# A change to a kernel

A Trainium2 kernel in raw Bass. Each change is traced through the code before it is run; then its result is given, and at the end why.

## The inputs

From the reference program:

~~~python
D_MODEL = 1024
BATCH = 1
SEQ = 512
DEPTH = 1
GRID_W = 64
CTX_LEN = 256
N_MIX_GROUPS = 4
D_GROUP = D_MODEL // N_MIX_GROUPS
D_MIX = N_MIX_GROUPS * D_GROUP
A_HEADS = 4
A_QK = 32
A_V = D_GROUP // A_HEADS
Q_BLOCK = 128
ROPE_BASE = 10000.0
B_HEADS = 4
B_DIM = D_GROUP // B_HEADS
WIN_R = 8
WIN_C = 16
POOL_SIZES = (2, 4, 8, 16)
POOL_CH = D_GROUP // len(POOL_SIZES)
HY_CH = D_GROUP
HY_ORDER = 2
HY_SHORT = 3
HY_BANDS = 16
HY_EMB = 1 + 2 * HY_BANDS
HY_HIDDEN = 64
HY_SIN_FREQ = 1.0
HY_MIN_DECAY = math.log(1e-2) / 1.5
HY_MAX_DECAY = math.log(1e-2) / 0.3
D_IN = 2 * A_HEADS * 2 * A_QK + A_HEADS * A_V + 3 * B_HEADS * B_DIM + D_GROUP + (HY_ORDER + 1) * HY_CH
N_EXPERTS = 16
N_EXPERT_GROUPS = 4
TOPK_GROUPS = 1
TOP_K = 2
D_EXPERT = 512
EPS = 1e-6
F32 = jnp.float32
DEPTH_2 = 2
N_META = 16
BLOCK = 128
META_PAD = BLOCK - N_META
RMS_EPS = 1e-6
NEG_INF = -1e30
LRU_WIDTH = D_MODEL // 2
LRU_HEADS = 8
LRU_BLOCK_W = LRU_WIDTH // LRU_HEADS
CONV_W = 4
LRU_C = 8.0
def setup_inputs(seed=0):
    out = dict(first_inputs(seed))
    for name, value in second_inputs(seed + 1).items():
        if name != "x":
            out[name + "_2"] = value
    return out
def setup_inputs(seed=0):
    import zlib
    import numpy as np
    out = dict(_drawn_inputs(seed))
    spreads = {}
    factors = {'a_lambda': 8.0,
     'b_rpb': 8.0,
     'mix_norm_ab_2': 3.708,
     'lru_b_a_2': 44.077,
     'lru_b_i_2': 32.54,
     'q_norm_2': 8.0,
     'k_norm_2': 8.0,
     'attn_sinks_2': 200.0,
     'mix_norm_ret_2': 75.863,
     'lru_conv_b_2': 4.927,
     'ffn_norm_2': 8.0}
    for name, (base, spread) in spreads.items():
        noise = np.random.default_rng([zlib.crc32(name.encode()), seed]).standard_normal(out[name].shape)
        drawn = base * np.exp(spread * noise) if base else spread * noise
        out[name] = jnp.asarray(drawn.astype(out[name].dtype))
    for name, factor in factors.items():
        out[name] = (out[name] * factor).astype(out[name].dtype)
    return out
~~~

## The kernel

This version passes the check below. Parts that the changes do not touch are left out, as marked.

~~~python
import math
from contextlib import ExitStack
import concourse.bass as bass
from concourse import mybir
ALU = mybir.AluOpType
ACT = mybir.ActivationFunctionType
AX_X = mybir.AxisListType.X
F32 = mybir.dt.float32
U32 = mybir.dt.uint32
I32 = mybir.dt.int32
P = 128
D = 1024
KT = D // P
S = 512
C = 256
META = 16
T2 = META + S
HALF2 = T2 // 2
NKEY = C + S
ST = S // P
NKT = NKEY // P
GRID = 64
WIN_R, WIN_C = 8, 16
HEADS = 4
DH = 64
# ... lines 26 to 30 left out
LAM_INIT = 0.8 - 0.6 * math.exp(0.0)
# ... lines 32 to 37 left out
RING = 12
TILE = 1024
# ... lines 40 to 54 left out
START, N_TILES = {}, 0
for _name, _n in STREAM:
    START[_name] = N_TILES
# ... lines 58 to 70 left out
    at, out = 0, {}
# ... lines 72 to 76 left out
    def __init__(self, banks, order, after, released, order_step=0, free_step=0):
        self.bank, self.banks, self.order, self.after, self.released = banks[0], banks, order, after, released
# ... lines 79 to 81 left out
        self.order = 0
        self.releases = [0] * 8
        self.last = [None] * 8
        self.turn = 0
    def take(self, *banks):
        after = sorted({self.last[b] for b in banks if self.last[b] is not None})
        first = banks[0]
        self.releases[first] += 1
        p = Product(banks, self.order, after, self.releases[first])
        for b in banks:
            self.last[b] = (first, self.releases[first])
        self.order += 1
        return p
    def many(self, n, banks=tuple(range(8))):
        out = []
        for _ in range(n):
# ... lines 98 to 105 left out
        for bank in set(pattern):
# ... lines 107 to 109 left out
    def settle(self):
        waits = sorted({x for x in self.last if x is not None})
        self.last = [(b, self.releases[b]) if self.releases[b] else None for b in range(8)]
        self.turn = 0
        return waits
# ... lines 115 to 123 left out
        self.turn = 0
# ... lines 125 to 135 left out
def plan():
# ... lines 137 to 147 left out
        r["hy_f", o] = b.many(4)
        r["hy_i", o] = b.many(2)
# ... lines 150 to 171 stand in the diff
    r["rank"], = b.many(1)
    r["slots"], = b.many(1)
    r["before_jobs"] = b.settle()
# ... lines 175 to 191 left out
    for n, halves in ((0, 2), (1, 1)):
# ... lines 193 to 197 left out
        if n == 0:
# ... lines 199 to 204 left out
            heads = [[b.take(seven_banks(j)[i]) for j in range(2)] for i in (P1, P2)]
            tails = [[b.take(x) for x in seven_banks(j)[P6:]] for j in range(2)]
# ... lines 207 to 213 stand in the diff
    if t == 0:
        return [(0, 0, META)]
# ... lines 216 to 220 left out
def swa_chunks(t):
# ... lines 222 to 224 left out
    if t >= 2:
        chunks += [(META + P, P, t)]
# ... lines 227 to 238 stand in the diff
    c_off, c_n = offsets(CONST)
    f_off, f_n = offsets(FILTER)
    with ExitStack() as ctx:
        def sb(name, *shape):
            return ctx.enter_context(nc.sbuf_tensor(name, [P, *shape], F32))
        def sem(name):
            return ctx.enter_context(nc.semaphore(name))
        ring = sb("ring", RING, TILE)
        x = sb("residual", KT, T2)
        h_flat = sb("normed", KT * NKEY)
        mix = sb("mixed", KT, T2)
# ... lines 250 to 252 left out
        tiny = sb("tiny", 640)
        arena = sb("arena", 23552)
        ps = ctx.enter_context(nc.psum_tensor("products", [P, 8, 512], F32))
        h1 = h_flat[:, :].rearrange("p (k t) -> p k t", k=KT)
        h2 = h_flat[:, 0:KT * T2].rearrange("p (k t) -> p k t", k=KT)
        def par(name):
            o, n = s_off[name]
            return small[:, o:o + n]
# ... lines 261 to 263 left out
        def piece(of, at, *shape):
            n = math.prod(shape)
            v = of[:, at:at + n]
            if len(shape) == 2:
                v = v.rearrange("p (a b) -> p a b", a=shape[0])
            if len(shape) == 3:
                v = v.rearrange("p (a b c) -> p a b c", a=shape[0], b=shape[1])
            if len(shape) == 4:
                v = v.rearrange("p (a b c e) -> p a b c e", a=shape[0], b=shape[1], c=shape[2])
            return v
        ident, ones, head_ones = con("ident"), con("ones"), con("head_ones")
        eps = tiny[:, 0:1]
        silu_c = piece(tiny, 2, KT, 2)
        mod1 = piece(tiny, 18, 16, 2)
        gain1 = piece(tiny, 50, KT, 2)
        mod2 = tiny[:, 66:98]
# ... lines 280 to 282 left out
        neg_lam = tiny[:, 180:181]
        sub_g = tiny[:, 181:182]
        neg_max = piece(tiny, 182, 2, 4)
        row_sum = piece(tiny, 190, 2, 4)
        row_inv = piece(tiny, 198, 2, 4)
# ... lines 288 to 292 left out
        sink_e = piece(tiny, 264, 2, 4)
        lane = tiny[:, 288:416]
        result_no = tiny[:, 416:424]
# ... lines 296 to 301 stand in the diff
        acc1 = piece(arena, 4096, 2, 2, TILE)
        sq_c = piece(arena, 15352, KT, C)
# ... lines 304 to 321 left out
        bias = piece(arena, 17656, HEADS, 15, GRID)
        rope_a = piece(arena, 21496, 2, S)
        pool_inv = piece(arena, 22520, 2, S)
        pool_w = piece(arena, 17400, 2, P)
        aq = piece(arena, 0, 2, S)
        ak = piece(arena, 1024, 2, NKEY)
# ... lines 328 to 340 stand in the diff
        sq_a = piece(arena, 0, KT, T2)
        rows = piece(arena, 0, ST, D)
# ... lines 343 to 348 left out
        both = piece(arena, 0, ST, D)
# ... lines 350 to 404 left out
        out_t = [piece(arena, 8192 + 2048 * i, 8, S // 2) for i in range(3)]
        out_sums = [piece(arena, 14880, 4, TILE), piece(mix_flat, 0, 4, TILE)]
# ... lines 407 to 412 stand in the diff
        act_step = sem("act_step")
# ... lines 414 to 419 left out
        silu_ready = sem("silu_c_ready")
        squares = sem("squares_ready")
        squares_summed = sem("squares_summed")
        rstd_ready = sem("rstd_ready")
        scaled = sem("h_scaled")
        h_ready = sem("h_ready")
# ... lines 426 to 434 stand in the diff
        rows_stored, places, gather_set, result_set = (sem(n) for n in (
            "token_rows_stored", "places_ready", "gather_indices_set", "result_indices_set"))
        e_landed = [sem(f"expert_tile_in_{i}") for i in range(RING)]
# ... lines 438 to 440 left out
        silu_out, hid_ready = sem("silu_ready"), sem("hidden_ready")
# ... lines 442 to 458 left out
        def bank(p, n=512):
            return ps[:, p.bank, 0:n]
        def wide(p, n):
            return ps[:, p.bank:p.bank + len(p.banks), :].rearrange("p b n -> p (b n)")[:, 0:n]
        def plus(value, step, it):
            return value + it * step if it is not None and step else value
        def ready(eng, p, it=None):
            eng.wait_ge(done, plus(p.order + 1, p.order_step, it))
        def read(eng, p, it=None):
            eng.wait_ge(bank_free[p.bank], plus(p.released, p.free_step, it))
        def read_last(eng, p, turns):
            eng.wait_ge(bank_free[p.bank], p.released + p.free_step * (turns - 1))
        def bcast(ap, axis, n):
            a = ap.unsqueeze(axis)
            shape = list(a.shape)
            shape[axis] = n
            return a.to_broadcast(shape)
# ... lines 476 to 481 left out
        class Steps:
            def __init__(self, eng, step):
                self.eng, self.step, self.n, self.it, self.per = eng, step, 0, None, 0
            def link(self, ins):
                ins.then_inc(self.step, 1)
                self.n += 1
                self.eng.wait_ge(self.step, plus(self.n, self.per, self.it))
# ... lines 489 to 495 left out
        def _(sp):
            mod1_end = START["mod1"] + 16
# ... lines 498 to 512 stand in the diff
                turns = (last - first) // RING
                if turns:
# ... lines 515 to 522 stand in the diff
            before = START["ab"]
            for n in range(RING):
                if n == 3:
                    sp.wait_ge(filter_rest_in, 16)
# ... lines 527 to 531 left out
            for t in range(ST):
                read(sp, r["rows"][2 * t])
                read(sp, r["rows"][2 * t + 1])
                sp.dma_start(token_rows[t * P:(t + 1) * P, :], rows[:, t, :]).then_inc(rows_stored, 16)
            sp.wait_ge(jobs_ready, 1)
# ... lines 537 to 553 left out
            for n in range(before, before + RING):
                sp.dma_start(ring[:, n % RING, :], d["weights"][n]).then_inc(landed[n % RING], 16)
# ... lines 556 to 558 left out
        def _(pool):
# ... lines 560 to 566 left out
            for to, name in ((bias, "bias"), (rope_a, "rope_a"), (pool_inv, "pool_inv"), (pool_w, "pool_w")):
# ... lines 568 to 573 stand in the diff
                pool.wait_ge(passed, before)
# ... lines 575 to 614 left out
        def _(pe):
            made = [0]
            tile_no = [0]
            def fill(p, it=None):
                for b, v in p.after:
                    pe.wait_ge(bank_free[b], plus(v, p.free_step, it))
            def finish(p, ins):
                assert p.order == made[0], (p.order, made[0])
                made[0] += 1
                ins.then_inc(done, 1)
# ... lines 625 to 630 left out
            def begin(ins):
                ins.then_inc(begun, 1)
# ... lines 633 to 776 left out
            def token_major(p, acts, w, n_tok, last, it=None):
                fill(p, it)
                for k in range(KT):
                    m = pe.matmul(ps[0:n_tok, p.bank, :], acts(k), w[k // 2][:, k % 2, :], start=(k == 0), stop=(k == KT - 1))
                    if last and k % 2 == 0:
# ... lines 782 to 846 stand in the diff
                summed_square(sq_a, [r["ms_2"]], [(0, S)], 1)
# ... lines 848 to 887 left out
                def turn():
                    for k in range(KT):
                        m = pe.transpose(ps[:, 2 + k // 4, (k % 4) * P:(k % 4 + 1) * P], job_in[:, k * P:(k + 1) * P], ident)
                        if k % 4 == 3:
                            m.then_inc(e_done, 1)
# ... lines 893 to 969 left out
                def scores(i):
                    t, a = GROUPS[i]
                    q0, nq = swa_queries(t)
                    p = r["swa_s", i]
                    fill(p)
                    for hh in range(4):
                        j, kv = 2 * a + hh // 2, hh % 2
                        o = DH * kv
                        for col, key, n in swa_keys(t):
                            m = pe.matmul(ps[0:nq, hh, col:col + n], qk[o:o + DH, j, q0:q0 + nq], qk[o:o + DH, 4, key:key + n],
                                          start=True, stop=True)
                    finish(p, m)
# ... lines 982 to 1200 left out
        def _(act):
# ... lines 1202 to 1207 left out
            def root(p_list, pieces, out):
                for p, (at, n) in zip(p_list, pieces):
                    ready(act, p)
                    act.activation(out[:, at:at + n], bank(p, n), ACT.Ln, bias=eps).then_inc(bank_free[p.bank], 1)
                for p, (at, n) in zip(p_list, pieces):
                    read(act, p)
                    act.activation(out[:, at:at + n], out[:, at:at + n], ACT.Exp, scale=-0.5).then_inc(rstd_ready, 1)
            def copy(p, out, src, scale=1.0, it=None):
                ready(act, p, it)
                act.activation(out, src, ACT.Copy, scale=scale).then_inc(bank_free[p.bank], 1)
# ... lines 1218 to 1261 left out
            def projections():
                scale = 32 ** -0.5
# ... lines 1264 to 1276 left out
                for t in range(NKT):
                    copy(r["v"][t], vals[:, t], bank(r["v"][t]).rearrange("p (a c) -> p a c", a=2))
# ... lines 1279 to 1301 stand in the diff
                act.wait_ge(mod2_ready, 1)
                for k in range(KT):
                    act.wait_ge(scaled, 2 * KT + k + 1)
                    act.activation(h2[:, k, 0:S], h2[:, k, 0:S], ACT.Identity, bias=mod2[:, 8 + k:9 + k]).then_inc(h_ready, 1)
                read(act, r["router"])
                act.activation(rt[1], rt[0], ACT.Exp).then_inc(route_exp, 1)
                for i, p in enumerate(r["rows"]):
                    copy(p, rows[:, i // 2, (i % 2) * 512:(i % 2 + 1) * 512], bank(p))
            def experts():
                act.wait_ge(jobs_ready, 1)
                n_jobs = act.value_load(n_jobs_i[0:1, 0:1], min_val=MIN_JOBS, max_val=MAX_JOBS)
                def turned(at, it):
                    for h in range(2):
                        act.wait_ge(e_done, plus(at + h, 5, it))
                        act.activation(job_t[:, 4 * h:4 * h + 4], ps[:, 2 + h, :].rearrange("p (k t) -> p k t", k=4), ACT.Copy)\
                           .then_inc(job_turned, 1)
# ... lines 1318 to 1470 left out
        def _(dve):
# ... lines 1472 to 1474 left out
            ts = dve.tensor_scalar
            stt = dve.scalar_tensor_tensor
            def add_square(sq, k, base, w):
                dve.wait_ge(squares, base + k + 1)
                if k > 0:
                    ins = tt_(sq[:, 0, 0:w], sq[:, 0, 0:w], sq[:, k, 0:w], ALU.add)
                    if k == KT - 1:
                        ins.then_inc(squares_summed, 1)
                    else:
                        link(ins)
            def norm(gain, src, dst, n, rs, sem_, root):
                dve.wait_ge(rstd_ready, ROOTS[root])
                for k in range(KT):
                    stt(dst[:, k, 0:n], src[:, k, 0:n], gain[:, k:k + 1], rs, ALU.mult, ALU.mult).then_inc(sem_, 1)
# ... lines 1489 to 1501 stand in the diff
                            if last_v:
                                dve.wait_ge(mod_read, i)
                            else:
                                dve.wait_ge(dve_step, first_sum[0])
                            ins = stt(acc, w, silu_c[:, k, v:v + 1], acc, ALU.mult, ALU.add)
                        if last_v:
                            ins.then_inc(mod_read, 1)
                        else:
# ... lines 1510 to 1515 stand in the diff
                dve.wait_ge(small_in, 16)
                dve.wait_ge(silu_ready, 1)
                for i, p in enumerate((r["f_h1"], r["f_h2"])):
# ... lines 1519 to 1523 left out
                    ts(a, bank(p)[0:64], b[0:64], None, ALU.add).then_inc(bank_free[p.bank], 1)
# ... lines 1525 to 1600 left out
            def projections():
# ... lines 1602 to 1605 left out
                for i in range(4):
                    p = r["rope"][i]
                    to = aq[:, i] if i < 2 else ak[:, i - 2, C:]
# ... lines 1609 to 1613 left out
                    dve.wait_ge(roped, i + 1)
# ... lines 1615 to 1621 left out
                for i in range(2):
                    for g in range(2):
                        w = 2 << (2 * i + g)
                        o = DH * g
                        mean = pool_s[2 * i + g][o:o + DH, i, 8 - w // 2:8 - w // 2 + S]
# ... lines 1627 to 1643 stand in the diff
                al = par("a_lambda").rearrange("p (v c) -> p v c", v=4)
# ... lines 1645 to 1693 stand in the diff
                tt_(mod2, ps[:, p.bank, 0:32], par("ada_b")[:, 16:48], ALU.add).then_inc(bank_free[p.bank], 1)
                read(dve, p)
                stt(gain2, mod2[:, 16:24], 1.0, par("norm2_g"), ALU.add, ALU.mult).then_inc(mod2_ready, 1)
                dve.wait_ge(mod2_ready, 1)
                for i, p in enumerate(r["w_out"]):
                    ready(dve, p)
                    xi = x[:, i, META:T2]
                    stt(xi, bank(p), mod2[:, i:i + 1], xi, ALU.mult, ALU.add).then_inc(bank_free[p.bank], 1)
# ... lines 1702 to 1874 left out
                def maxima(i):
                    t, a = GROUPS[i]
                    nq, (col, _, n) = swa_queries(t)[1], swa_keys(t)[-1]
                    mc, mw = SWA_MASKS.get(t, (0, col + n))
                    p = r["swa_s", i]
                    ready(dve, p)
                    s = ps[0:nq, 0:4, 0:col + n]
                    link(tt_(s, s, bcast(swa_mask[0:nq, mc:mc + mw], 1, 4), ALU.add))
                    nm = neg_max[0:nq, i % 2]
                    link(dve.tensor_reduce(nm, s, AX_X, ALU.max, negate=True))
                    link(tt_(nm, nm, neg_sink[0:nq, 4 * a:4 * a + 4], ALU.min))
                    tt_(sink_d[0:nq, i % 2], nm, neg_sink[0:nq, 4 * a:4 * a + 4], ALU.subtract).then_inc(swa_max, 1)
                def take_o(i):
                    t, a = GROUPS[i]
                    q0, nq = swa_queries(t)
                    p = r["swa_o", i]
                    ready(dve, p)
                    dve.tensor_copy(mix[:, 4 + 2 * a:6 + 2 * a, q0:q0 + nq],
                                    ps[:, p.bank, 0:2 * P].rearrange("p (j q) -> p j q", j=2)[:, :, 0:nq]).then_inc(bank_free[p.bank], 1)
# ... lines 1894 to 2215 left out
    head_ones = np.kron(np.eye(2), np.ones((DH, DH)))
# ... lines 2217 to 2223 left out
    earlier = (i[:, None] < i[None, :]).astype(f)
    out["const"] = np.concatenate([np.eye(P), ones, head_ones, swap_a, swap_q, win, falling, earlier], 1)
    inv = 10000.0 ** (-np.arange(8, dtype=f) / 8)
# ... lines 2227 to 2233 left out
    inv = 500000.0 ** (-np.arange(8, dtype=f) / 8)
    a = t[None, :] * inv[r % 8][:, None]
    on = (r < 16)[:, None]
    out["rope_q"] = np.stack([np.where(on, np.cos(a), 1.0), np.where(on, np.where(r < 8, -1, 1)[:, None] * np.sin(a), 0.0)], 1)
    inv = 10000.0 ** (-np.arange(P, dtype=f) / P)
# ... lines 2239 to 2260 left out
    inv = []
    for w in (2, 4, 8, 16):
        inv.append(1.0 / (np.clip(t + w // 2, 0, S) - np.clip(t - w // 2, 0, S)))
    inv = np.repeat(np.stack(inv), DH, 0).reshape(2, P, S).transpose(1, 0, 2)
    out["pool_inv"] = inv
    return {k: np.ascontiguousarray(v, dtype=np.float32) for k, v in out.items()}
def lay_out(x, c, ctx, c_ctx, norm1_g, norm2_g, ada_w, ada_b, w_in, w_out, a_lambda, a_subln_g, b_rpb,
# ... lines 2268 to 2283 left out
    def tiles(w):
        w = np.asarray(w)
        kk, m = w.shape
        return w.reshape(kk // P, P, m // P, P).transpose(2, 1, 0, 3).reshape(m // P, P, kk)
# ... lines 2288 to 2303 left out
    w_in0, w_out0, ada0 = (np.asarray(w)[0] for w in (w_in, w_out, ada_w))
    ada = ada0.reshape(KT, P, 6, TILE).transpose(2, 0, 1, 3).reshape(6 * KT, P, TILE)
# ... lines 2306 to 2312 left out
    ab = np.asarray(ab_w_in_2)[0]
    q_heads = np.array([4 * kv + j for j in range(4) for kv in range(2)])
    q_cols = (q_heads[:, None] * DH + np.arange(DH)).ravel()
    ab_tiles = np.concatenate([tiles(ab[:, 0:1024]), tiles(ab[:, 1024:1536][:, q_cols]), tiles(ab[:, 1536:1664])])
    ab_v = tiles(ab[:, 1664:1792])
# ... lines 2318 to 2333 left out
    for h in range(RET_HEADS):
        heads += [moving(ret[:, 2048 + h * 512:2560 + h * 512]), tiles(ret[:, h * 256:h * 256 + 256]),
                  tiles(ret[:, 1024 + h * 256:1280 + h * 256]), tiles(ret[:, 4096 + h * 512:4608 + h * 512])]
# ... lines 2337 to 2343 stand in the diff
        assert parts[name].shape == (n, P, TILE), (name, parts[name].shape)
    weights = np.concatenate([parts[name] for name, _ in STREAM], 0)
    small = {
# ... lines 2347 to 2349 left out
        "subln_g": np.tile(np.asarray(a_subln_g).reshape(DH, 1), (2, 1)), "pool_scale": rows(pool_scale),
# ... lines 2351 to 2364 left out
    wide = np.pad(rpb, ((0, 0), (1, 1), (GRID - WIN_C, GRID - WIN_C)))
# ... lines 2366 to 2368 left out
    bias = np.concatenate([picked[:, :, 1:16], picked[:, :, 0:15]], 0)
# ... lines 2370 to 2374 left out
    def feature_major(v):
        v = np.asarray(v)
        return v.reshape(-1, KT, P).transpose(2, 1, 0)
# ... lines 2378 to 2398 left out
~~~

## The check

Each version is built for the chip and then run in the instruction-level simulator with its race detector on. The run must end, and the outputs must be finite and agree with the reference within bounds. A version can fail by a data race, a semaphore race, a deadlock, NaN or inf, wrong values, a read of memory that it has not written, or a refusal by the build. The simulator fills memory that was never written with NaN and refuses most reads of bytes that still belong to an earlier tile.

## Change 1, to the kernel above

~~~diff
--- before.py
+++ after.py
@@ -150,22 +150,29 @@
     for name, n in (("aq", 2), ("ak", 4), ("rope", 4), ("bq", 2), ("bk", 4), ("pool", 2), ("v", NKT),
                     ("pool_w", 2)):
         r[name] = b.many(n)
-    r["mod2"] = b.take(7)
-    b.order -= 1
-    pair = 0
-    for i in range(-1, len(UNITS)):
-        if i + 1 < len(UNITS):
-            r["scores", i + 1] = []
-            for _ in range(2 if UNITS[i + 1][0] == "A" else 1):
-                r["scores", i + 1].append(b.take(2 * pair, 2 * pair + 1))
-                pair = 1 - pair
-        if i >= 0:
-            r["T", i] = [b.take(4), b.take(5)]
-            r["PV", i] = b.take(6)
-    r["mod2"].order = b.order
-    b.order += 1
-    r["subln"] = [b.take(4), b.take(5)]
-    r["before_w_out"] = b.settle()
+    def scores(s, kind):
+        if s < len(STEPS):
+            r["scores", s, kind] = b.take(0, 1, 2) if kind == "A" else b.take(3, 4)
+    def turned(s, kind):
+        r["T", s, kind] = [b.take(5), b.take(6)]
+    def weighed(s, kind):
+        if s >= 0:
+            r["PV", s, kind] = b.take(7)
+    scores(0, "A")
+    scores(0, "B")
+    for s in range(len(STEPS)):
+        scores(s + 1, "A")
+        turned(s, "A")
+        weighed(s - 1, "B")
+        scores(s + 1, "B")
+        turned(s, "B")
+        weighed(s, "A")
+        if s in OUT_AT:
+            r["OT", OUT_AT[s]] = [b.take(5), b.take(6)]
+    weighed(len(STEPS) - 1, "B")
+    r["mod2"] = b.take(0)
+    r["OT", ST - 1] = [b.take(5), b.take(6)]
+    b.turn = 1
     r["w_out"] = b.many(8)
     r["ms_2"], r["router"] = b.many(2)
     r["rows"] = b.many(8)
@@ -207,7 +214,8 @@
             r["ret_out"] = [[heads[0][j], heads[1][j], *tails[j]] for j in range(2)]
             r["ret_out"] += [[b.take(x) for x in seven_banks(j)] for j in range(2)]
     return r
-UNITS = [(a, h, t) for a in "AB" for h in range(HEADS) for t in range(ST)]
+STEPS = [(t, h) for t in range(ST) for h in range(HEADS)]
+OUT_AT = {HEADS * t + 5: t for t in range(ST - 1)}
 GROUPS = [(t, a) for t in range(5) for a in range(2)]
 HALVES2 = [(0, HALF2), (HALF2, HALF2)]
 def swa_keys(t):
@@ -227,12 +235,14 @@
     return chunks
 SWA_MASKS = {0: (2 * META + 3 * P, META), 1: (META + 2 * P, META + P)}
 ROOTS, _made = {}, 0
-for _name, _n in (("ms_x", 1), ("ms_c", 1), ("subln", 2), ("ms_2", 1), ("ms_f", 1), ("ms_ab", 2), ("qk_ms", 10),
+for _name, _n in (("ms_x", 1), ("ms_c", 1), ("ms_2", 1), ("ms_f", 1), ("ms_ab", 2), ("qk_ms", 10),
                   (("ffn_ms", 0), 2), ("ms_ret", 2), (("ffn_ms", 1), 1)):
     _made += _n
     ROOTS[_name] = _made
-MIXED_1 = 4
+MIXED_1 = 2
 MIXED_2 = MIXED_1 + 4
+def mod2_tile(j):
+    return 2 * (j % 2) + j // 16, j // 2 % 8
 def two_blocks(nc, d):
     r = plan()
     s_off, s_n = offsets(SMALL)
@@ -296,6 +306,7 @@
         partition = tiny[:, 424:425]
         pool_turn = tiny[:, 426:427]
         unused_row = tiny[:, 425:426]
+        sub_ms, sub_ln, sub_rs = (tiny[:, a:a + HEADS] for a in (428, 432, 436))
         kc = piece(arena, 0, ST, 2, 256)
         ks = piece(arena, 2048, ST, 2, 256)
         dft = piece(arena, 4096, 2, ST, S)
@@ -328,13 +339,14 @@
         bq = piece(arena, 2560, 2, S)
         bk = piece(arena, 3584, 2, NKEY)
         vals = piece(arena, 5120, NKT, 2, 256)
-        o_a = piece(arena, 8192, 2, S)
-        prob = piece(arena, 9216, 2, 2, NKEY)
+        o_tok = piece(arena, 8192, 2, 2, 256)
+        prob_a = piece(arena, 9216, 2, NKEY)
+        prob_b = arena[:, 10752:10752 + NKEY]
         prob_t = piece(arena, 12288, 2, NKT, P)
         raw_a = piece(arena, 13824, 4, S)
-        prob_sq = piece(arena, 13824, 2, S)
-        sub_rs_t = arena[:, 14848:15872]
+        o_sq = arena[:, 13824:13824 + 256]
         acc2 = piece(h_flat, D, 4, TILE)
+        mod_term = h_flat[:, 5 * D:6 * D]
         pool_u = piece(arena, 9216, 2, S + 16)
         pool_s = [piece(arena, 10272 + 1056 * i, 2, S + 16) for i in range(4)]
         pool_y = piece(arena, 9216 + 1056 * 5, 2, S)
@@ -407,6 +419,7 @@
         landed = [sem(f"weights_in_{i}") for i in range(RING)]
         begun = sem("tile_begun")
         mod_read = sem("modulation_tiles_read")
+        mod_scaled, mod_added = sem("pool_modulation_scaled"), sem("pool_modulation_added")
         done = sem("products_done")
         bank_free = [sem(f"bank_free_{i}") for i in range(8)]
         dve_step = sem("dve_step")
@@ -426,9 +439,10 @@
         mod1_ready, mod2_ready = sem("mod1_ready"), sem("mod2_ready")
         conv_ready, spec_ready, z_ready = sem("conv_ready"), sem("spectrum_ready"), sem("z_ready")
         roped, pooled = sem("roped"), sem("pooled")
-        max_ready, exp_ready, prob_ready = sem("max_ready"), sem("exp_ready"), sem("prob_ready")
+        half_scored = sem("bank_of_both_score_halves_written")
+        max_a, max_b, prob_ready, inv_b = sem("max_a"), sem("max_b"), sem("prob_ready"), sem("row_inverse_b")
         bias_set, lam_arg, lam_exp = sem("bias_set"), sem("lam_arg"), sem("lam_exp")
-        sub_sq = sem("o_a_squares")
+        sub_sum, sub_logs, sub_root, sub_done = (sem(n) for n in ("o_a_squares", "o_a_logs", "o_a_roots", "o_a_normed"))
         mixed = sem("mixed_ready")
         route_exp, chosen, jobs_ready = (sem(n) for n in ("router_exp", "experts_chosen", "jobs_ready"))
         passed = sem("waits_passed")
@@ -498,15 +512,16 @@
             mod2, mod2_end = START["mod2"], START["mod2"] + 32
             def read_by(t):
                 if t < mod1_end:
-                    return mod_read, t + 1
+                    return mod_read, t + 1, RING
                 if t < mod2:
-                    return begun, t - mod1_end + 2
+                    return begun, t - mod1_end + 2, RING
                 if t < mod2_end:
-                    return mod_read, 16 + t - mod2 + 1
-                return begun, t - mod1_end - 32 + 3
+                    j = t - mod2
+                    return (mod_added, j // 2 + 1, RING // 2) if j % 2 else (mod_read, 16 + j // 2 + 1, RING // 2)
+                return begun, t - mod1_end - 32 + 3, RING
             def load(n):
                 if n >= RING:
-                    sem_, value = read_by(n - RING)
+                    sem_, value, _ = read_by(n - RING)
                     sp.wait_ge(sem_, value)
                 sp.dma_start(ring[:, n % RING, :], d["weights"][n]).then_inc(landed[n % RING], 16)
             def stream(first, last):
@@ -515,8 +530,8 @@
                     with sp.Fori(0, turns) as it:
                         for s in range(RING):
                             n = first + s
-                            sem_, value = read_by(n - RING)
-                            sp.wait_ge(sem_, it * RING + value)
+                            sem_, value, step = read_by(n - RING)
+                            sp.wait_ge(sem_, it * step + value)
                             sp.dma_start(ring[:, n % RING, :], d["weights"][it * RING + n]).then_inc(landed[n % RING], 16)
                 for n in range(first + turns * RING, last):
                     load(n)
@@ -568,6 +583,20 @@
                 pool.dma_start(to, d[name]).then_inc(att_in, 16)
             ready(pool, r["mod1"])
             pool.dma_start(dft, d["dft_half"]).then_inc(dft_in, 16)
+            pool.wait_ge(silu_ready, 1)
+            ready(pool, r["scores", 0, "A"])
+            for j in range(1, 32, 2):
+                n = START["mod2"] + j
+                part, k = mod2_tile(j)
+                w = ring[:, n % RING, :]
+                pool.wait_ge(landed[n % RING], 16 * (n // RING + 1))
+                if k == 0:
+                    pool.tensor_scalar(acc2[:, part], w, silu_c[:, k, 0:1], None, ALU.mult).then_inc(mod_added, 1)
+                else:
+                    pool.tensor_scalar(mod_term, w, silu_c[:, k, 0:1], None, ALU.mult).then_inc(mod_scaled, 1)
+                    pool.wait_ge(mod_scaled, j // 2 - part + 2)
+                    pool.tensor_tensor(acc2[:, part], acc2[:, part], mod_term, ALU.add).then_inc(mod_added, 1)
+                pool.wait_ge(mod_added, j // 2 + 1)
             pool.wait_ge(jobs_ready, 1)
             n_jobs = pool.value_load(n_jobs_i[0:1, 0:1], min_val=MIN_JOBS, max_val=MAX_JOBS)
             def waited(before):
@@ -782,65 +811,94 @@
                         begin(m)
                 finish(p, m)
             def attentions():
-                def scores(i):
-                    kind, h, t = UNITS[i]
-                    for c, p in enumerate(r["scores", i]):
+                def scores(s, kind):
+                    if s == len(STEPS):
+                        return
+                    t, h = STEPS[s]
+                    p = r["scores", s, kind]
+                    o = 64 * (h % 2)
+                    fill(p)
+                    if kind == "A":
+                        for c, at, key, width in ((0, 0, 0, 512), (1, NKEY, 0, 256), (1, 1024, 256, 512), (0, 512, 512, 256)):
+                            rows_ = slice(o + 32 * c, o + 32 * c + 32)
+                            if at == 512:
+                                pe.wait_ge(half_scored, s + 1)
+                            m = pe.matmul(wide(p, 2 * NKEY)[:, at:at + width], aq[rows_, h // 2, t * P:(t + 1) * P],
+                                          ak[rows_, h // 2, key:key + width], start=True, stop=True)
+                            if s == 0 and at == 0:
+                                begin(m)
+                            if at == NKEY:
+                                m.then_inc(half_scored, 1)
+                    else:
+                        for at, width in ((0, 512), (512, 256)):
+                            m = pe.matmul(wide(p, NKEY)[:, at:at + width], bq[o:o + DH, h // 2, t * P:(t + 1) * P],
+                                          bk[o:o + DH, h // 2, at:at + width], start=True, stop=True)
+                    finish(p, m)
+                def turn(s, kind):
+                    of = prob_a[:, 0] if kind == "A" else prob_b
+                    if kind == "A":
+                        pe.wait_ge(prob_ready, s + 1)
+                    else:
+                        read(pe, r["scores", s, "B"])
+                    for j, p in enumerate(r["T", s, kind]):
                         fill(p)
-                        if kind == "A":
-                            o, n, q, k = 64 * (h % 2) + 32 * c, 32, aq, ak
-                            if i == 0 and c == 0:
-                                pe.wait_ge(roped, 4)
-                                read(pe, r["ak"][3])
-                                read(pe, r["ak"][1])
-                        else:
-                            o, n, q, k = 64 * (h % 2), 64, bq, bk
-                        for at, width in ((0, 512), (512, 256)):
-                            m = pe.matmul(wide(p, NKEY)[:, at:at + width], q[o:o + n, h // 2, t * P:(t + 1) * P],
-                                          k[o:o + n, h // 2, at:at + width], start=True, stop=True)
-                            if i == 0 and c == 0 and at == 0:
-                                begin(m)
+                        for kt in range(4 * j, min(4 * j + 4, NKT)):
+                            m = pe.transpose(ps[:, p.bank, (kt % 4) * P:(kt % 4 + 1) * P], of[:, kt * P:(kt + 1) * P], ident)
                         finish(p, m)
+                def weigh(s, kind):
+                    t, h = STEPS[s]
+                    a = "AB".index(kind)
+                    p = r["PV", s, kind]
+                    fill(p)
+                    for kt in range(NKT):
+                        if kt % 4 == 0:
+                            read(pe, r["T", s, kind][kt // 4])
+                        m = pe.matmul(ps[:, p.bank, 0:DH], prob_t[:, a, kt, :], vals[:, kt, a, h * DH:(h + 1) * DH],
+                                      start=(kt == 0), stop=(kt == NKT - 1))
+                    finish(p, m)
+                def feature_major(t):
+                    pe.wait_ge(sub_done, t + 1)
+                    read(pe, r["PV", HEADS * t + 3, "B"])
+                    for a, p in enumerate(r["OT", t]):
+                        fill(p)
+                        for c in range(2):
+                            m = pe.transpose(ps[:, p.bank, c * P:(c + 1) * P], o_tok[:, t % 2, a, c * P:(c + 1) * P], ident)
+                        finish(p, m)
+                pe.wait_ge(roped, 4)
+                for j in (1, 3):
+                    read(pe, r["ak"][j])
+                scores(0, "A")
                 read(pe, r["bq"][1])
                 for j in range(4):
                     read(pe, r["bk"][j])
+                scores(0, "B")
                 for j in range(NKT):
                     read(pe, r["v"][j])
-                fill(r["mod2"])
-                scores(0)
-                for i, (kind, h, t) in enumerate(UNITS):
-                    if i + 1 < len(UNITS):
-                        scores(i + 1)
-                    pe.wait_ge(prob_ready, i + 1)
-                    for j, p in enumerate(r["T", i]):
-                        fill(p)
-                        for kt in range(4 * j, min(4 * j + 4, NKT)):
-                            m = pe.transpose(ps[:, p.bank, (kt % 4) * P:(kt % 4 + 1) * P], prob[:, i % 2, 0, kt * P:(kt + 1) * P], ident)
-                        finish(p, m)
-                    p = r["PV", i]
-                    fill(p)
-                    o = DH * (h % 2)
-                    for kt in range(NKT):
-                        if kt % 4 == 0:
-                            read(pe, r["T", i][kt // 4])
-                        m = pe.matmul(ps[o:o + DH, p.bank, 0:P], vals[:, kt, 0 if kind == "A" else 1, h * DH:(h + 1) * DH],
-                                      prob_t[:, i % 2, kt, :], start=(kt == 0), stop=(kt == NKT - 1))
-                    finish(p, m)
+                for s in range(len(STEPS)):
+                    scores(s + 1, "A")
+                    turn(s, "A")
+                    if s > 0:
+                        weigh(s - 1, "B")
+                    scores(s + 1, "B")
+                    turn(s, "B")
+                    weigh(s, "A")
+                    if s in OUT_AT:
+                        feature_major(OUT_AT[s])
+                weigh(len(STEPS) - 1, "B")
                 p = r["mod2"]
+                fill(p)
+                pe.wait_ge(mod_read, 16 + 16)
+                pe.wait_ge(mod_added, 16)
                 for i in range(32):
-                    if i % 8 == 0:
-                        pe.wait_ge(mod_read, 16 + i + 8)
                     m = pe.matmul(ps[:, p.bank, i:i + 1], acc2[:, i // 8, (i % 8) * P:(i % 8 + 1) * P], ones[:, 0:1],
                                   start=True, stop=True)
                 finish(p, m)
                 tile_no[0] += 32
-                for c, p in enumerate(r["subln"]):
-                    fill(p)
-                    pe.wait_ge(sub_sq, 1)
-                    finish(p, pe.matmul(bank(p), head_ones, prob_sq[:, c], start=True, stop=True))
+                feature_major(ST - 1)
             def first_out():
-                for b, v in r["before_w_out"]:
-                    pe.wait_ge(bank_free[b], v)
                 pe.wait_ge(mixed, MIXED_1)
+                for p in r["pool_w"] + r["OT", ST - 1]:
+                    read(pe, p)
                 for i in range(8):
                     linear(k8(weights("w_out", i)), mix[:, :, 0:S], [r["w_out"][i]], [(0, S)])
             def router():
@@ -1279,23 +1337,53 @@
             def attentions():
                 act.wait_ge(lam_arg, 1)
                 act.activation(lam_t[:, 66:68], lam_t[:, 64:66], ACT.Exp).then_inc(lam_exp, 1)
-                unit = [0]
-                def exps(i):
-                    for c, p in enumerate(r["scores", i]):
-                        unit[0] += 1
-                        act.wait_ge(max_ready, unit[0])
-                        act.activation(prob[:, i % 2, c], wide(p, NKEY), ACT.Exp, bias=neg_max[:, i % 2, c:c + 1],
-                                       accum_out=row_sum[:, i % 2, c:c + 1]).then_inc(bank_free[p.bank], 1)
-                exps(0)
-                for i in range(len(UNITS)):
-                    for j, p in enumerate(r["T", i]):
+                def exps(s, kind):
+                    if s == len(STEPS):
+                        return
+                    p = r["scores", s, kind]
+                    act.wait_ge(max_a if kind == "A" else max_b, s + 1)
+                    for c in range(2 if kind == "A" else 1):
+                        i = c if kind == "A" else 2
+                        to, of = (prob_a[:, c], wide(p, 2 * NKEY)[:, c * NKEY:(c + 1) * NKEY]) if kind == "A" else (prob_b, wide(p, NKEY))
+                        ins = act.activation(to, of, ACT.Exp, bias=neg_max[:, s % 2, i:i + 1], accum_out=row_sum[:, s % 2, i:i + 1])
+                    ins.then_inc(bank_free[p.bank], 1)
+                def turned(s, kind):
+                    for j, p in enumerate(r["T", s, kind]):
                         n = 4 if j == 0 else 2
-                        copy(p, prob_t[:, i % 2, 4 * j:4 * j + n], bank(p, n * P).rearrange("p (k q) -> p k q", k=n))
-                    if i + 1 < len(UNITS):
-                        exps(i + 1)
-                read(act, r["PV", HEADS * ST - 1])
-                act.activation(prob_sq, o_a, ACT.Square, scale=DH ** -0.5).then_inc(sub_sq, 1)
-                root(r["subln"], [(0, S), (S, S)], sub_rs_t)
+                        copy(p, prob_t[:, "AB".index(kind), 4 * j:4 * j + n], bank(p, n * P).rearrange("p (k q) -> p k q", k=n))
+                def weighed(s, kind):
+                    t, h = STEPS[s]
+                    if kind == "B":
+                        act.wait_ge(inv_b, s + 1)
+                    p = r["PV", s, kind]
+                    copy(p, o_tok[:, t % 2, "AB".index(kind), h * DH:(h + 1) * DH], bank(p, DH),
+                         row_inv[:, s % 2, 0:1] if kind == "A" else row_inv[:, s % 2, 2:3])
+                def roots(t):
+                    act.wait_ge(sub_sum, t + 1)
+                    act.activation(sub_ln, sub_ms, ACT.Ln, bias=eps, scale=1.0 / DH).then_inc(sub_logs, 1)
+                    act.wait_ge(sub_logs, t + 1)
+                    act.activation(sub_rs, sub_ln, ACT.Exp, scale=-0.5).then_inc(sub_root, 1)
+                def feature_major(t):
+                    for a, p in enumerate(r["OT", t]):
+                        copy(p, mix[:, 2 * a:2 * a + 2, t * P:(t + 1) * P], bank(p, 2 * P).rearrange("p (c q) -> p c q", c=2),
+                             sub_g if a == 0 else 1.0)
+                exps(0, "A")
+                exps(0, "B")
+                for s in range(len(STEPS)):
+                    turned(s, "A")
+                    if s > 0:
+                        weighed(s - 1, "B")
+                    exps(s + 1, "A")
+                    turned(s, "B")
+                    exps(s + 1, "B")
+                    weighed(s, "A")
+                    if s % HEADS == 0 and s > 0:
+                        roots(s // HEADS - 1)
+                    if s in OUT_AT:
+                        feature_major(OUT_AT[s])
+                weighed(len(STEPS) - 1, "B")
+                roots(ST - 1)
+                feature_major(ST - 1)
             def router():
                 squares_of(x[:, :, META:T2], sq_a, S, lambda k: read(act, r["w_out"][k]))
                 root([r["ms_2"]], [(0, S)], rstd)
@@ -1489,13 +1577,13 @@
             first_sum = [0]
             def mod_terms(first, last):
                 for i in range(first, last):
-                    n = START["mod1"] + i if i < 16 else START["mod2"] + i - 16
+                    n = START["mod1"] + i
                     w = ring[:, n % RING, :]
                     part, k = i // 8, i % 8
                     dve.wait_ge(landed[n % RING], 16 * (n // RING + 1))
-                    for v in range(2 if i < 16 else 1):
-                        acc = acc1[:, part, v] if i < 16 else acc2[:, part - 2]
-                        last_v = v == 1 or i >= 16
+                    for v in range(2):
+                        acc = acc1[:, part, v]
+                        last_v = v == 1
                         if k == 0:
                             ins = ts(acc, w, silu_c[:, k, v:v + 1], None, ALU.mult)
                         else:
@@ -1510,6 +1598,16 @@
                             ins.then_inc(dve_step, 1)
                             me.n += 1
                             first_sum[0] = me.n
+            def mod2_term(j):
+                n = START["mod2"] + j
+                part, k = mod2_tile(j)
+                w, acc = ring[:, n % RING, :], acc2[:, part]
+                dve.wait_ge(landed[n % RING], 16 * (n // RING + 1))
+                if k == 0:
+                    ts(acc, w, silu_c[:, k, 0:1], None, ALU.mult).then_inc(mod_read, 1)
+                else:
+                    dve.wait_ge(mod_read, 16 + j // 2)
+                    stt(acc, w, silu_c[:, k, 0:1], acc, ALU.mult, ALU.add).then_inc(mod_read, 1)
             def filters():
                 dve.memset(eps, EPS)
                 dve.memset(sin2[64:65], 1.0).then_inc(eps_set, 1)
@@ -1627,17 +1725,12 @@
                         link(tt_(mean, mean, pool_inv[o:o + DH, i], ALU.mult))
                         ins = tt_(pool_y[o:o + DH, i], mean, pool_u[o:o + DH, i, 8:8 + S], ALU.subtract)
                     ins.then_inc(pooled, 1)
-                for i, p in enumerate(r["pool_w"]):
-                    ready(dve, p)
-                    ts(mix[:, 4 + i, 0:S], bank(p), par("pool_scale")[:, i:i + 1], None, ALU.mult).then_inc(bank_free[p.bank], 1)
-            def attentions():
                 link(dve.tensor_tensor_scan(lane, ones, ones, -1.0, ALU.mult, ALU.add))
                 link(dve.tensor_reduce(partition, con("earlier"), AX_X, ALU.add))
                 link(ts(partition, partition, -1.0, float(P - 1), ALU.mult, ALU.add))
                 link(ts(unused_row, partition, float(2 * S + 1), None, ALU.add))
                 link(ts(result_no, lane[:, 0:2 * ST], float(P), 1.0, ALU.mult, ALU.add))
                 link(ts(result_no, result_no, partition, None, ALU.add))
-                ready(dve, r["v"][-1])
                 for h in range(HEADS):
                     ins = tt_(bias[:, h], bias[:, h], bcast(con("win_mask"), 1, 15), ALU.add)
                 link(ins)
@@ -1645,49 +1738,58 @@
                 link(tt_(lam_t[:, 0:64].rearrange("p (a c) -> p a c", a=2), al[:, 0:4:2], al[:, 1:4:2], ALU.mult))
                 dve.tensor_reduce(lam_t[:, 64:66], lam_t[:, 0:64].rearrange("p (a c) -> p a c", a=2), AX_X, ALU.add)\
                     .then_inc(lam_arg, 1)
+                link(ts(sub_g, par("subln_g"), 1.0 - LAM_INIT, None, ALU.mult))
+                for i, p in enumerate(r["pool_w"]):
+                    ready(dve, p)
+                    ts(mix[:, 4 + i, 0:S], bank(p), par("pool_scale")[:, i:i + 1], None, ALU.mult).then_inc(bank_free[p.bank], 1)
+            def attentions():
+                def maxima(s, kind):
+                    if s == len(STEPS):
+                        return
+                    t, h = STEPS[s]
+                    p = r["scores", s, kind]
+                    ready(dve, p)
+                    if kind == "A":
+                        dve.tensor_reduce(neg_max[:, s % 2, 0:2], wide(p, 2 * NKEY).rearrange("p (c k) -> p c k", c=2), AX_X, ALU.max,
+                                          negate=True).then_inc(max_a, 1)
+                    else:
+                        sc = wide(p, NKEY)
+                        b = bias[:, h, 7 - 2 * t:15 - 2 * t, :].rearrange("p a b -> p (a b)")
+                        link(tt_(sc[:, C:NKEY], sc[:, C:NKEY], b, ALU.add))
+                        dve.tensor_reduce(neg_max[:, s % 2, 2:3], sc, AX_X, ALU.max, negate=True).then_inc(max_b, 1)
+                def joined(s):
+                    read(dve, r["scores", s, "A"])
+                    sums, inv = row_sum[:, s % 2], row_inv[:, s % 2]
+                    link(dve.reciprocal(inv[:, 0:2], sums[:, 0:2]))
+                    link(stt(inv[:, 1:2], inv[:, 1:2], neg_lam, sums[:, 0:1], ALU.mult, ALU.mult))
+                    stt(prob_a[:, 0], prob_a[:, 1], inv[:, 1:2], prob_a[:, 0], ALU.mult, ALU.add).then_inc(prob_ready, 1)
+                def head_squares(t):
+                    read(dve, r["PV", HEADS * t + 3, "A"])
+                    of = o_tok[:, t % 2, 0]
+                    link(tt_(o_sq, of, of, ALU.mult))
+                    dve.tensor_reduce(sub_ms, o_sq.rearrange("p (h c) -> p h c", h=HEADS), AX_X, ALU.add).then_inc(sub_sum, 1)
+                def head_norm(t):
+                    dve.wait_ge(sub_root, t + 1)
+                    of = o_tok[:, t % 2, 0].rearrange("p (h c) -> p h c", h=HEADS)
+                    tt_(of, of, bcast(sub_rs, 2, DH), ALU.mult).then_inc(sub_done, 1)
+                maxima(0, "A")
                 dve.wait_ge(lam_exp, 1)
                 link(tt_(neg_lam, lam_t[:, 67:68], lam_t[:, 66:67], ALU.subtract))
                 link(ts(neg_lam, neg_lam, -LAM_INIT, None, ALU.add))
-                link(ts(sub_g, par("subln_g"), 1.0 - LAM_INIT, None, ALU.mult))
-                def maxima(i):
-                    kind, h, t = UNITS[i]
-                    for c, p in enumerate(r["scores", i]):
-                        ready(dve, p)
-                        s = wide(p, NKEY)
-                        if kind == "B":
-                            b = bias[:, h, 7 - 2 * t:15 - 2 * t, :].rearrange("p a b -> p (a b)")
-                            link(tt_(s[:, C:NKEY], s[:, C:NKEY], b, ALU.add))
-                        dve.tensor_reduce(neg_max[:, i % 2, c:c + 1], s, AX_X, ALU.max, negate=True).then_inc(max_ready, 1)
-                def take_o(i):
-                    kind, h, t = UNITS[i]
-                    p = r["PV", i]
-                    o = DH * (h % 2)
-                    ready(dve, p)
-                    to = o_a[o:o + DH, h // 2] if kind == "A" else mix[o:o + DH, 2 + h // 2]
-                    dve.tensor_copy(to[:, t * P:(t + 1) * P], ps[o:o + DH, p.bank, 0:P]).then_inc(bank_free[p.bank], 1)
-                maxima(0)
-                for i, (kind, h, t) in enumerate(UNITS):
-                    n = 2 if kind == "A" else 1
-                    for p in r["scores", i]:
-                        read(dve, p)
-                    inv = row_inv[:, i % 2]
-                    link(dve.reciprocal(inv[:, 0:n], row_sum[:, i % 2, 0:n]))
-                    p0, p1 = prob[:, i % 2, 0], prob[:, i % 2, 1]
-                    if kind == "A":
-                        link(tt_(inv[:, 1:2], inv[:, 1:2], neg_lam, ALU.mult))
-                        link(ts(p1, p1, inv[:, 1:2], None, ALU.mult))
-                        stt(p0, p0, inv[:, 0:1], p1, ALU.mult, ALU.add).then_inc(prob_ready, 1)
-                    else:
-                        ts(p0, p0, inv[:, 0:1], None, ALU.mult).then_inc(prob_ready, 1)
-                    if i + 1 < len(UNITS):
-                        maxima(i + 1)
-                    if i >= 1:
-                        take_o(i - 1)
-                    mod_terms(16 + i, 17 + i)
-                take_o(len(UNITS) - 1)
-                dve.wait_ge(rstd_ready, ROOTS["subln"])
-                for c in range(2):
-                    stt(mix[:, c, 0:S], o_a[:, c], sub_g, sub_rs_t[:, c * S:(c + 1) * S], ALU.mult, ALU.mult).then_inc(mixed, 1)
+                maxima(0, "B")
+                for s in range(len(STEPS)):
+                    joined(s)
+                    if s in OUT_AT:
+                        head_norm(OUT_AT[s])
+                    maxima(s + 1, "A")
+                    if s % HEADS == 0 and s > 0:
+                        head_squares(s // HEADS - 1)
+                    mod2_term(2 * s)
+                    read(dve, r["scores", s, "B"])
+                    dve.reciprocal(row_inv[:, s % 2, 2:3], row_sum[:, s % 2, 2:3]).then_inc(inv_b, 1)
+                    maxima(s + 1, "B")
+                head_squares(ST - 1)
+                head_norm(ST - 1)
             def first_out():
                 p = r["mod2"]
                 ready(dve, p)
@@ -2337,7 +2439,7 @@
     ro = np.asarray(ret_w_out_2)[0]
     ro = tiles(ro).reshape(KT, P, 2, TILE).transpose(0, 2, 1, 3).reshape(16, P, TILE)
     parts = {"dft": k["dft"], "mod1": ada[:16], "hyena": hy[[4, 5, 0, 1, 2, 3]], "mixers": mixers, "values": values,
-             "mod2": ada[16:], "w_out": tiles(w_out0), "ab": ab_tiles, "ab_values": ab_v,
+             "mod2": np.stack([ada[16 + 8 * mod2_tile(j)[0] + mod2_tile(j)[1]] for j in range(32)]), "w_out": tiles(w_out0), "ab": ab_tiles, "ab_values": ab_v,
              "lru_gates": gates, "ab_out": ab_o, "ffn0": ffn[0], "ret": np.concatenate(heads), "ret_out": ro,
              "ffn1": ffn[1]}
     for name, n in STREAM:
~~~

### Trace

1. Hunks in order.
- `plan`: A scores take banks 0-2, B scores 3-4, T and OT 5 and 6, PV 7, mod2 0; `settle` is removed and `b.turn = 1`.
- `STEPS` (16 pairs t, h), `OUT_AT` = {5:0, 9:1, 13:2}; `ROOTS` loses subln; `MIXED_1` 4 to 2; `mod2_tile`.
- Buffers: `sub_ms/ln/rs` at tiny 428-439, `o_tok` 8192-9215, `prob_a` 9216-10751, `prob_b` 10752-11519, `o_sq` 13824-14079, `mod_term` h_flat 5120-6143; new semaphores.
- SP: ring reuse waits split between `mod_read` and `mod_added`.
- Pool: 16 odd mod2 tiles.
- PE, ACT, DVE: attentions rewritten; DVE setup moved into projections; `mod2_term`.
- Host: mod2 tiles reordered.

2. Plan against PE order. PE runs scores 0A, 0B, then per s: scores A, turn A, weigh B (s>0), scores B, turn B, weigh A, feature_major; then weigh 15B, mod2, OT 3. This is the `take` order, so the `finish` assertion holds. Each product has one release on its first bank. `w_out` starts at bank 1, behind the release (0, n) of scores 15A; its eighth product, bank 0, follows the mod2 release, which DVE `first_out` gives before it touches `w_out`.

3. A scores layout. Columns 0-511 (c0, keys 0-511, bank 0), 768-1023 (c1, keys 0-255, bank 1), 1024-1535 (c1, keys 256-767, bank 2), 512-767 (c0, keys 512-767, bank 1). No matmul crosses a bank. Two row tiles write bank 1, which the Trainium skill (PSUM — Partial Sum Buffer) lists as a collision. `half_scored` rises on the `at == NKEY` matmul and `pe.wait_ge(half_scored, s + 1)` precedes `at == 512`. Each matmul is start and stop, so cleared bits cost nothing.

4. Pool counts. j=1: part 2, k 0, `mod_added` 1. j=3: wait `mod_scaled` 1-2+2=1. j=15: 7, the seventh scale. j=17: part 3, k 0. j=19: 9-3+2=8. j=31: 14, all 14 scales. `pool.wait_ge(mod_added, j // 2 + 1)` keeps `mod_term` from being rewritten early. All operands are SBUF. `acc2` spans h_flat 1024-5119, `mod_term` sits directly after it; both overlay `h1`, and `ready(pool, r["scores", 0, "A"])` follows every projection matmul, since matmuls complete in order.

5. DVE and SP counts. `mod2_term(2s)` gives parts 0 and 1, `mod_read` 17 to 32; s=1 waits 17, its predecessor. PE waits 32 and 16, the totals. In `stream`, 12 tiles advance j//2 by 6, equal to `RING // 2`. Odd tile j releases its slot at `mod_added` j//2+1, after its scale (j=3: 2). The loop bounds in lines 498-512 are not printed. The `begun` count keeps its one `begin` at s=0. Host tile j is `ada[16+8*part+k]`, which matches the accumulators.

6. Is `prob_a` overwritten while PE transposes it? exps(s+1,A) follows `turned(s,"A")`, whose `ready` covers both transposes, which waited `prob_ready` s+1 from `joined`. exps(s+1,B) likewise follows `turned(s,"B")`. For `prob_t[:,0]`: turned(s+1,A) comes after weighed(s,A)'s `ready` on PV(s,A); weighed(s-1,B) precedes turned(s,B). Both orders hold.

7. First exps against the pooling buffers. `prob_a` overlays `pool_u` and `pool_s[0]`, `prob_b` overlays `pool_s[0..1]`; `max_a` 1 rises on DVE after the linked pooling, and PE scores follow the `pool_w` products. `o_sq` overlays `raw_a`, finished at `roped` 4, which PE waits for ahead of the PV that `head_squares` reads.

8. Small vectors. `neg_max[:, s%2]` rewrite by maxima(s+2,A) follows `joined(s+1)`'s read of a later release. `row_sum` A rewrite at exps(s+2,A) waits `max_a` s+3, after `joined(s)`. Does `joined(s+2)` rewrite `row_inv[:, s%2, 0]` before ACT weighed(s,A) reads it? `joined(s+2)` reads the release by exps(s+2,A), issued on ACT after weighed(s,A); the Trainium skill (PSUM — Partial Sum Buffer) gives the ScalarE queue as strict FIFO. A chain also exists: weighed(s,A) releases bank 7, weigh(s,B) fills it, ACT weighed(s,B) waits on that, then exps(s+2,A). For B: reciprocal s+2 follows exps(s+2,B), after turned(s+1,B), whose PE product follows scores(s+2,B); weighed(s,B) releases bank 7 to weigh(s+1,A), which comes later than turn(s+1,B). So on this path ACT queue order, with four instructions between, separates that read from the increment that frees the DVE write. An increment on a later compute instruction of an in-order queue implies the earlier compute instruction's read is over.

9. Subln chain. t=0: `head_squares` at s=4 reads PV(3,A) release; earlier heads were released before that bank was refilled. ACT `roots(0)` at s=4, DVE `head_norm(0)` at s=5, PE feature_major at s=5 waits `sub_done` 1 and PV(3,B). `sub_ms` rewrite at s=8 follows `sub_root` 1; `sub_rs` rewrite follows `sub_sum` 2, which comes from a DVE instruction after `head_norm(0)`. `o_tok[:,0]` is rewritten at weighed(8,A), after ACT feature_major(0) waited on OT 0. For t=3 the rewrite of `o_tok[:,1]` at s=12 follows OT 1 at s=9.

10. Cycles? At s=4 DVE needs PV(3,A), released in ACT step 3. ACT `roots(0)` needs only `head_squares`, which precedes `mod2_term(8)`. At s=5 `head_norm(0)` needs ACT step 4 complete: exps(5,B) needs maxima(5,B) from DVE step 4, weighed(4,A) needs PE weigh(4,A); neither needs DVE step 5. scores(s+1,B) needs exps(s,B), done a step earlier. `mod2_term` depends on loads gated by `begun`, available after scores 0A, and from tile 12 on by Pool (`mod_added`) and DVE's own earlier terms (`mod_read`), all of them for earlier tiles. Pool reaches `jobs_ready` only after its 16 tiles. The tail runs weigh 15B, mod2, `head_squares(3)`, `roots(3)`, `head_norm(3)`, OT 3 without a backward wait.

11. Values. `prob_a0 = e0 + e1*(neg_lam*sum0/sum1)`, scaled by 1/sum0 per query partition at evacuation: e0/sum0 + neg_lam*e1/sum1, as before. PV output is [128 queries, 64]. Norm: mean of 64 squares plus eps, Ln, Exp(-0.5). After transposition partition p is head-dim p%64, matching `sub_g` tiled twice; A fills `mix` 0-1, B 2-3. `bias` setup precedes maxima and is linked. `neg_lam` is written before `joined(0)`.

12. Constants. Two `mixed` increments and two `rstd_ready` increments are removed, matching `MIXED_1` and `ROOTS`. `first_out` reads `pool_w` and OT 3 releases. The `act.wait` in `copy` is `ready`, so OT copies follow their transposes.

13. Legality. `copy` now passes an AP as `scale` to `ACT.Copy`; the Trainium skill (ScalarE activation tables) says pointer scale works with any table but Copy gets special operand handling, without detail. The removed `ready(dve, r["v"][-1])` stood before the `bias` add; the wait for the `bias` DMA is in unprinted lines. `bias` (17656 up) overlays `sq_c`, long finished. PSUM bank pairs: DVE maxima and ACT exps are separated by `max_a`/`max_b`; PE writes banks 0-2 only after the exps release.

14. Weighing. No certain fault was found in the printed lines. The riskiest new accesses are the two row tiles in bank 1, closed by `pe.wait_ge(half_scored, s + 1)`, and Pool's writes over `h1`, closed by `ready(pool, r["scores", 0, "A"])`. Residual risks are the reuse of `row_inv` B and the pointer scale on Copy. The version is expected to pass.

Verdict before the run: it passes the check (chance of passing: 62 in 100).

### Result

The version passed the check. It also gave the right result on a Trainium2 chip.

## Why change 1 passed

A near version failed with a data race:

~~~text
PsumBankConflict: PSUM bank conflict (core 0): PE WRITE(products) and the earlier PE WRITE(products) both use PSUM bank 1, partitions 0-31, and nothing orders them: the earlier instruction is PE instruction #450 and engine PE is only synchronized with PE instructions through #448. PSUM collision: two Tensor Engine matmuls from different row tiles (stationary operands at SBUF partitions 32 and 0, tiling mode 32x128) write the same PSUM bank quadrant (partitions 0-127 and 0-127) without ordering. The PE array runs different row tiles of one tiling mode concurrently; on trn2 this is NRT error 1004 (PSUM_COLLISION) at 4 or more fp32 columns per matmul and silently wrong sums at 1-2 columns.
[cut]
~~~

From that version to this one:

~~~diff
--- before.py
+++ after.py
@@ -440,4 +440,5 @@
         conv_ready, spec_ready, z_ready = sem("conv_ready"), sem("spectrum_ready"), sem("z_ready")
         roped, pooled = sem("roped"), sem("pooled")
+        half_scored = sem("bank_of_both_score_halves_written")
         max_a, max_b, prob_ready, inv_b = sem("max_a"), sem("max_b"), sem("prob_ready"), sem("row_inverse_b")
         bias_set, lam_arg, lam_exp = sem("bias_set"), sem("lam_arg"), sem("lam_exp")
@@ -821,8 +822,12 @@
                         for c, at, key, width in ((0, 0, 0, 512), (1, NKEY, 0, 256), (1, 1024, 256, 512), (0, 512, 512, 256)):
                             rows_ = slice(o + 32 * c, o + 32 * c + 32)
+                            if at == 512:
+                                pe.wait_ge(half_scored, s + 1)
                             m = pe.matmul(wide(p, 2 * NKEY)[:, at:at + width], aq[rows_, h // 2, t * P:(t + 1) * P],
                                           ak[rows_, h // 2, key:key + width], start=True, stop=True)
                             if s == 0 and at == 0:
                                 begin(m)
+                            if at == NKEY:
+                                m.then_inc(half_scored, 1)
                     else:
                         for at, width in ((0, 512), (512, 256)):
~~~

The A scores pack two 768-column halves into banks 0-2, so bank 1 is shared: `(1, NKEY, 0, 256)` writes columns 768-1023 and `(0, 512, 512, 256)` writes columns 512-767. Their operands come from `rows_ = slice(o + 32 * c, o + 32 * c + 32)`, so for h = 0 they start at partitions 32 and 0, two different row tiles. That matches the message: bank 1, stationary operands at partitions 32 and 0, tiling mode 32x128. It names #450 as the earlier write, with PE synchronized only through #448; that is likely the `at == NKEY` matmul.

The deciding rule is stated by the message and by the Trainium skill (PSUM — Partial Sum Buffer), which agree: matmuls from different row tiles of one tiling mode run concurrently and must not write one bank quadrant without synchronization. The columns here are disjoint, and the detector still refused the pair. PE program order is not enough.

`m.then_inc(half_scored, 1)` fires when the `at == NKEY` matmul completes, once per step, and `pe.wait_ge(half_scored, s + 1)` holds the `at == 512` matmul until then. Before the change each half took its own pair, `b.take(2 * pair, 2 * pair + 1)`, so no bank was shared. No chip run of the near version is shown; at 256 columns the message predicts error 1004.

The trace in hindsight. Step 3 decided it: it found both row tiles in bank 1 and closed the risk with `pe.wait_ge(half_scored, s + 1)`, the line the near version lacked. Step 8 says "with four instructions between" for B; between `weighed(s, "B")` and the freeing `exps(s + 2, "B")` ACT issues two exps of A and two turned B copies, so the count holds. Step 13 is false where it says that `bias` overlays `sq_c`: `piece(arena, 15352, KT, C)` holds 8 * 256 = 2048 columns and ends at 17399, below `bias` at 17656, so the two share nothing. Step 5 is false where it says that the loop bounds stand in unprinted lines 498-512: the diff prints those lines, and what is left out is the calls of `stream` that give `first` and `last`. Neither slip changes the verdict. Steps 5 and 13 rested on left-out lines (loop bounds, `bias` wait). The result settles the pointer `scale` on `ACT.Copy` (built, right on chip) and that the race detector accepts the `row_inv` reuse.

To carry over. When a change packs matmuls of one tiling mode whose operands start at different 32-partition row tiles into one PSUM bank quadrant, map each output's columns to banks and check that a wait that covers the earlier matmul's completion, or an explicit drain, stands before the later one; PE program order and disjoint columns do not separate them.
